# A change to a kernel

A Trainium2 kernel in raw Bass. Each change is traced through the code before it is run; then its result is given, and at the end why.

## The inputs

From the reference program:

~~~python
D_MODEL = 1024
BATCH = 1
SEQ = 1024
DEPTH = 1
NORM_EPS = 1e-6
GLA_HEADS = 4
GLA_DK = 64
GLA_DV = 128
GLA_GATE_RANK = 16
GLA_GATE_TEMP = 16.0
GLA_CHUNK = 64
GLA_KW = GLA_HEADS * GLA_DK
GLA_VW = GLA_HEADS * GLA_DV
HGRN_HEADS = 4
HGRN_DIM = 128
HGRN_CHUNK = 64
HGRN_W = HGRN_HEADS * HGRN_DIM
SSM_D_INNER = D_MODEL
SSM_HEAD_DIM = 64
SSM_HEADS = SSM_D_INNER // SSM_HEAD_DIM
SSM_GROUPS = 4
SSM_STATE = 128
SSM_CONV = 4
SSM_CHUNK = 128
SSM_CONV_DIM = SSM_D_INNER + 2 * SSM_GROUPS * SSM_STATE
N_BRANCHES = 3
MOE_GROUPS = 4
MOE_EXPERTS_PER_GROUP = 8
MOE_EXPERTS = MOE_GROUPS * MOE_EXPERTS_PER_GROUP
MOE_TOP_K = 2
MOE_FF = 512
MOE_BLOCK = 128
IN_SPLITS = (GLA_KW, GLA_KW, GLA_VW, GLA_GATE_RANK, GLA_VW,
             HGRN_W, HGRN_W, HGRN_W, HGRN_W,
             SSM_D_INNER, SSM_CONV_DIM, SSM_HEADS,
             N_BRANCHES * D_MODEL)
kernel_name = "hybrid_gla_hgrn2_ssd_hmoe"
~~~

The reference program's inputs, by name, type and shape:

~~~text
x: float32 [1, 1024, 1024]
norm1_w: float32 [1, 1024]
w_in: float32 [1, 1024, 9760]
gla_gk_up: float32 [1, 16, 256]
gla_gk_bias: float32 [1, 256]
gla_norm_w: float32 [1, 512]
hgrn_lb_logits: float32 [1, 512]
hgrn_norm_w: float32 [1, 512]
ssm_conv_w: float32 [1, 4, 2048]
ssm_conv_b: float32 [1, 2048]
ssm_dt_bias: float32 [1, 16]
ssm_a_log: float32 [1, 16]
ssm_d: float32 [1, 16]
ssm_norm_w: float32 [1, 1024]
w_br_gla: float32 [1, 512, 1024]
w_br_hgrn: float32 [1, 512, 1024]
w_br_ssm: float32 [1, 1024, 1024]
w_out: float32 [1, 1024, 1024]
norm2_w: float32 [1, 1024]
router_group_w: float32 [1, 1024, 4]
router_group_b: float32 [1, 4]
router_expert_w: float32 [1, 1024, 32]
router_expert_b: float32 [1, 32]
moe_w_gate: float32 [1, 32, 1024, 512]
moe_w_up: float32 [1, 32, 1024, 512]
moe_w_down: float32 [1, 32, 512, 1024]
final_norm_w: float32 [1024]
~~~

## The kernel

This version passes the check below. Parts that the changes do not touch are left out, as marked.

~~~python
import math
from contextlib import ExitStack
import numpy as np
import concourse.bass as bass
from concourse import mybir
F32 = mybir.dt.float32
F32R = mybir.dt.float32r
I32 = mybir.dt.int32
U32 = mybir.dt.uint32
U8 = mybir.dt.uint8
ALU = mybir.AluOpType
ACT = mybir.ActivationFunctionType
# ... lines 13 to 16 left out
CH = 128
# ... lines 18 to 65 left out
def norm1_and_decays(nc, io, dr, ident, h_hi, h_lo, w_raw, w_hi, w_lo, x_n, qk_stored):
# ... lines 67 to 73 left out
    with ExitStack() as ctx:
        sb = lambda name, shape, dt=F32: ctx.enter_context(nc.sbuf_tensor(name, shape, dt))
# ... lines 76 to 142 left out
        def _(sp):
# ... lines 144 to 183 left out
        def _(pool):
# ... lines 185 to 216 left out
        def _(act):
# ... lines 218 to 259 left out
        def _(dve):
# ... lines 261 to 308 left out
            def to_abs(q):
# ... lines 310 to 313 left out
                if q == 0:
                    own.link(nc.vector.tensor_copy(glow[:], acc[0][0:GLA_RANK, :]))
                    r = slice(DT, DT + 16)
                    nc.vector.tensor_scalar(xs[b][r, :], acc[0][r, :], dt_bias[r, :], None, ALU.add).then_inc(acc_free, 1)
                    dve.wait_ge(acc_free, 1)
                else:
                    r = slice(0, P)
# ... lines 321 to 328 left out
            for q in range(N_CHAIN):
# ... lines 330 to 337 left out
                if q == 0:
                    r = slice(DT, DT + 16)
# ... lines 340 to 353 left out
        def _(pe):
# ... lines 355 to 363 left out
            def half_tile(q, half, hi, lo):
                hs = slice(half * 512, half * 512 + 512)
                for k in range(KT):
                    if half == 0 and (q, k) in TURNS:
                        turn(TURNS[q, k])
                    for w, h in ((hi, h_hi), (hi, h_lo), (lo, h_hi)):
                        ins = nc.tensor.matmul(acc[q][:, hs], w[:, k, :], h[:, k, hs], start=k == 0 and w is hi and h is h_hi,
                                               stop=k == KT - 1 and w is lo, skip_group_check=True)
                if half:
                    ins.then_inc(mm_done, 1)
            def tile(q, hi, lo):
                for k in range(KT):
                    for w, h in ((hi, h_hi), (hi, h_lo), (lo, h_hi)):
                        for half in range(2):
                            hs = slice(half * 512, half * 512 + 512)
                            ins = nc.tensor.matmul(acc[q % 3][:, hs], w[:, k, :], h[:, k, hs],
                                                   start=k == 0 and w is hi and h is h_hi,
                                                   stop=k == KT - 1 and w is lo, skip_group_check=True)
# ... lines 382 to 385 left out
            for half in range(2):
                pe.wait_ge(h_ready, NCH // 2 * (half + 1))
                for q in range(FIRST):
                    if half == 0 and q < 2:
                        pe.wait_ge((v_split, w_split)[q], 1)
                    ws = slice((q - 1) * P, q * P)
                    half_tile(q, half, *((v_hi, v_lo) if q == 0 else (w_hi[0][:, :, ws], w_lo[0][:, :, ws])))
            def pair(i, q):
                pe.wait_ge(w_split, i + 1)
                for a in range(2):
# ... lines 396 to 399 left out
                    ws = slice(a * P, (a + 1) * P)
# ... lines 401 to 403 left out
            for g in range(GK_T):
                q = 1 + HF_T + g
                pe.wait_ge(acc_free, q - 2)
                for half in range(2):
                    hs = slice(half * 512, half * 512 + 512)
# ... lines 409 to 413 left out
def project(nc, io, dr, h_hi, h_lo, w_raw, w_hi, w_lo, l_raw, l_hi, l_lo, qk_stored, stored):
# ... lines 415 to 422 left out
    assert len(HEAD) + sum(n for _, n, _, _ in LOOPS) == 2 * PROJECT_STORES
    with ExitStack() as ctx:
        sb = lambda name, shape, dt=F32: ctx.enter_context(nc.sbuf_tensor(name, shape, dt))
# ... lines 426 to 457 left out
        def _(sp):
# ... lines 459 to 470 left out
        def _(pool):
# ... lines 472 to 488 left out
        def _(act):
# ... lines 490 to 518 left out
        def _(dve):
# ... lines 520 to 523 left out
            pairs, t0 = [(n, sum(m for _, m, _, _ in LOOPS[:q])) for q, (_, n, kind, _) in enumerate(LOOPS) if kind == "conv"][0]
# ... lines 525 to 544 left out
        def _(pe):
# ... lines 546 to 577 left out
def mixers(nc, io, dr, ident, h_hi, h_lo, l_raw, l_hi, l_lo, stored):
    LEVELS = [64 >> n for n in range(7)]
    NL = len(LEVELS)
    NE = NL + 1
    NS = NL + 2
    CT = 6
    QT = 8
    NH = GLA_HEADS + HG_HEADS
    N_PAR = 5
    HALF = P // 2
    GH = SSM_HEADS // SSM_GROUPS
    LAST = NCH - 1
    with ExitStack() as ctx:
        sb = lambda name, shape, dt=F32: ctx.enter_context(nc.sbuf_tensor(name, shape, dt))
        sem = semaphores(nc, ctx, stored)
        many = lambda n, name, shape, dt=F32: [sb(f"{name}{b}", shape, dt) for b in range(n)]
        q_in, k_in, b_in = many(2, "q_in", [P, QT, CH]), many(2, "k_in", [P, CT, CH]), many(2, "b_in", [P, CT, CH])
# ... lines 595 to 605 left out
        k_lv, q_lv = many(2, "k_lv", [P, CT * CH]), many(2, "q_lv", [P, QT * HALF])
# ... lines 607 to 613 left out
        mask_f = sb("mask_f", [P, HALF])
        mask = many(NL, "mask", [P, NH * HALF], U8)
# ... lines 616 to 620 left out
        psum = ctx.enter_context(nc.psum_tensor("psum", [P, 8, 512], F32))
        two = lambda n: psum[:, n:n + 2, :].rearrange("p a b -> p (a b)")
        sc_ps = [psum[:, 0, :], psum[:, 1, :]]
# ... lines 624 to 705 left out
        def _(sp):
# ... lines 707 to 710 left out
            def load_qk(c):
                b = c % 2
                sp.dma_start(k_in[b][:, 0:2, :], tiles(dr["qk"][256:512], c)).then_inc(qk_loaded[b], 16)
                sp.dma_start(k_in[b][:, 2:6, :], tiles(dr["k_hg"], c)).then_inc(qk_loaded[b], 16)
                gq = tiles(dr["qk"][0:256], c)
                for a in range(2):
                    r = slice(a * HALF, (a + 1) * HALF)
                    sp.dma_start(q_in[b][r, 2 * a:2 * a + 2, :], gq[r]).then_inc(qk_loaded[b], 16)
                sp.dma_start(q_in[b][:, 4:8, :], tiles(dr["silu_a"][512:1024], c)).then_inc(qk_loaded[b], 16)
# ... lines 720 to 730 left out
            def load_eb(c):
                for a in range(2):
                    sp.dma_start(eb_in[a * HALF:(a + 1) * HALF, :, :],
                                 dr["b_ssm"][a::2, c * CH:(c + 1) * CH].unsqueeze(0).to_broadcast([HALF, 8, CH])).then_inc(eb_loaded, 16)
# ... lines 735 to 752 left out
            for a in range(2):
                sp.dma_start(d_col[a * HALF:(a + 1) * HALF, :], io["ssm_d"][a::2].unsqueeze(0).to_broadcast([HALF, 8]))\
# ... lines 755 to 786 left out
        def _(pool):
            for b in range(2):
                nc.gpsimd.memset(q_in[b][:, 0:4, :], 0.0).then_inc(q_zeroed, 1)
            n = 0
            for lv, h in enumerate(LEVELS):
                nb = CH // (2 * h)
                if lv:
                    pool.wait_ge(mask_ready, lv)
# ... lines 795 to 812 left out
        def _(act):
# ... lines 814 to 835 left out
            def relative(c, lv):
                i, h = NE * c + lv, LEVELS[lv]
# ... lines 838 to 856 left out
            def body(c):
# ... lines 858 to 870 left out
                def differences(heads):
                    for h in heads:
# ... lines 873 to 895 left out
                nc.scalar.copy(flat(k_in[b][:]), mid_ps[:, 0:CT * P]).then_inc(kT_ready, 1)
# ... lines 897 to 929 left out
        def _(dve):
# ... lines 931 to 943 left out
            for b in range(2):
                own.link(nc.vector.memset(k_lv[b][:], 0.0))
            for lv in range(NL):
                dve.wait_ge(mask_sem, 3 * lv + 3)
                nc.vector.tensor_copy(mask[lv][:].rearrange("p (a h) -> p a h", h=HALF),
                                      mask_f[:].unsqueeze(1).to_broadcast([P, NH, HALF])).then_inc(mask_ready, 1)
# ... lines 950 to 953 left out
            def intra_in(c, s):
                dve.wait_ge(intra_ready, 2 * c + s + 1)
                ks = slice(4 * s, 4 * s + 4)
# ... lines 957 to 966 left out
            def dec(i):
                c, lv = divmod(i, NE)
# ... lines 969 to 971 left out
                if lv == 0:
# ... lines 973 to 976 left out
                if lv < NL:
                    h = LEVELS[lv]
# ... lines 979 to 1005 left out
            def body(c):
                b, h0 = c % 2, PREFIX + PER_CHUNK * c
                def factors(lv):
                    h, e = LEVELS[lv], ex[(NE * c + lv) % 3]
                    dve.wait_ge(e_ready, NE * c + lv + 1)
                    v = lambda x: x.rearrange("p (n w) -> p n w", w=2 * h)
                    k6 = v(flat(k_in[b][:]))
                    q8 = q_in[b][:].rearrange("p a (n w) -> p a n w", w=2 * h)
                    e6 = e[:].rearrange("p (a n w) -> p a n w", a=CT, w=2 * h)
                    ql = q_lv[lv % 2][:].rearrange("p (a n h) -> p a n h", a=QT, h=h)
                    tt(v(k_lv[lv % 2][:])[:, :, 0:h], k6[:, :, 0:h], v(e[:])[:, :, 0:h], ALU.mult)
                    tt(ql[:, 0:2], q8[:, 0:2, :, h:2 * h], e6[:, 0:2, :, h:2 * h], ALU.mult)
                    tt(ql[:, 2:8], q8[:, 2:8, :, h:2 * h], e6[:, :, :, h:2 * h], ALU.mult).then_inc(qk_ready, 1)
                def diagonal_in(a):
# ... lines 1020 to 1024 left out
                    nc.vector.copy_predicated(score[:, a * 512:(a + 1) * 512], mask_d[:], sc_ps[a]).then_inc(score_ready, 1)
                def scores_in(lv):
                    n, h = NS * c + 2 + lv, LEVELS[lv]
# ... lines 1028 to 1031 left out
                    nc.vector.copy_predicated(score[:].rearrange("p (n w) -> p n w", w=2 * h)[:, :, h:2 * h],
                                              v(mask[lv][:]), v(sc_ps[lv % 2])).then_inc(score_ready, 1)
# ... lines 1034 to 1073 left out
                factors(5)
                late(h0 + 1)
                scores_in(4)
                factors(6)
                dve.wait_ge(xT_ready, c + 1)
                tt(xdt[:], mid_ps.rearrange("p (h e) -> p h e", e=SSM_HD),
                   tok[:, c, 1, :].unsqueeze(2).to_broadcast([P, SSM_HEADS, SSM_HD]), ALU.mult).then_inc(xdt_ready, 1)
                scores_in(5)
                dec(i0 + 8)
                dve.wait_ge(e_ready, NE * c + NE)
                dve.wait_ge(qk_ready, NE * c + NL)
                tt(k_in[b][:], k_in[b][:], ex[(NE * c + NL) % 3][:].rearrange("p (a t) -> p a t", t=CH), ALU.mult).then_inc(qk_ready, 1)
                dve.wait_ge(eb6_ready, c + 1)
                tt(q_in[b][:, 0:2, :], q_in[b][:, 0:2, :], b_in[b][:, 0:2, :], ALU.mult)
                tt(q_in[b][:, 2:8, :], q_in[b][:, 2:8, :], b_in[b][:], ALU.mult).then_inc(q_dec_ready, 1)
                scores_in(6)
                dve.wait_ge(wexp_ready, c + 1)
                dve.wait_ge(cbm_ready, c + 1)
                w4 = wmat[:].rearrange("p (g r) t -> p g r t", r=GH)
                tt(w4, w4, cbm[:].unsqueeze(2).to_broadcast([P, SSM_GROUPS, GH, CH]), ALU.mult).then_inc(w_ready, 1)
                if c:
                    ssm_out(c - 1)
                dec(i0 + 9)
                dec(i0 + 10)
                late(h0 + 2)
                dve.wait_ge(small_ready, c + 1)
                dve.wait_ge(inter_ready, c + 1)
                if c:
                    dve.wait_ge(yb_ready, c)
                tt(yt[:], inter_ps.rearrange("p (k t) -> p k t", t=CH), eb_in[:], ALU.mult).then_inc(inter_used, 1)
                late(h0 + 3)
                dve.wait_ge(upd_ready, c + 1)
                own.link(tt(state[:], state[:], b_in[b][:, :, CH - 1:CH].to_broadcast([P, CT, P]), ALU.mult))
                tt(state[:], state[:], mid_ps[:, 0:CT * P].rearrange("p (a e) -> p a e", e=P), ALU.add).then_inc(state_ready, 1)
                dve.wait_ge(inter_used, c + 1)
                intra_in(c, 0)
            project_stored(dve)
            for i in range(3):
                dec(i)
            late(1)
            for c in range(NCH):
                if c == 1:
                    dve.wait_ge(par_in, 16 * N_PAR)
                body(c)
            intra_in(LAST, 1)
            x_in_sum(LAST)
            z_gated(LAST)
            gla_hgrn_out(LAST)
            for h in range(PREFIX + PER_CHUNK * NCH - 1, LATE_H):
                late(h)
            ssm_out(LAST)
        @block.tensor
        def _(pe):
            at = [0]
            def fill(n):
                for _ in range(n):
                    h, i = divmod(at[0], LATE_MM)
                    at[0] += 1
                    t, half, k, q = h // 2, h % 2, i // 3, i % 3
                    bank = late_bank(h)
                    if i == 0:
                        if t >= 2:
                            pe.wait_ge(l_split, t - 1)
                        before = [g for g in range(h) if late_bank(g) == bank]
                        if before:
                            pe.wait_ge(l_evicted, before[-1] + 1)
                        if bank == 0:
                            pe.wait_ge(inter_used, NCH)
                    w, x = ((l_hi, h_hi), (l_hi, h_lo), (l_lo, h_hi))[q]
                    ins = nc.tensor.matmul(psum[:, bank, :], w[t % 2][:, k, :], x[:, k, half * 512:half * 512 + 512],
                                           start=i == 0, stop=i == LATE_MM - 1, skip_group_check=True)
                    if i == LATE_MM - 1:
                        ins.then_inc(l_done, 1)
            SLOT = LATE_MM // 3
            def heads():
                for h in range(GLA_HEADS):
                    yield h, h // 2 + 2 * (h % 2), h // 2, slice(HALF * (h % 2), HALF * (h % 2) + HALF)
                for h in range(HG_HEADS):
                    yield GLA_HEADS + h, 4 + h, 2 + h, slice(0, P)
            def level(c, lv):
# ... lines 1154 to 1163 stand in the diff
                pe.wait_ge(qk_loaded[b], 80 * turns(c))
# ... lines 1165 to 1174 stand in the diff
                pe.wait_ge(o_used, c + 1)
                for g in range(SSM_GROUPS):
                    ins = nc.tensor.matmul(o_ps[:, g * 256:(g + 1) * 256], bT[:, g, :], xdt[:, g * GH:(g + 1) * GH, :], start=True, stop=True)
                ins.then_inc(hupd_ready, 1)
            def ssm_means(c):
                pe.wait_ge(sq2_ready, c + 1)
                pe.wait_ge(ms_read, c + 1)
                s2 = yb.rearrange("p (g a) t -> p a g t", a=2)
                for a in range(2):
                    ins = nc.tensor.matmul(mid_ps[:, 0:512], mean_b[:], s2[:, a], start=a == 0, stop=a == 1)
                ins.then_inc(ms2_ready, 1)
            def intra(c, s):
                if s == 0:
                    pe.wait_ge(w_ready, c + 1)
                    pe.wait_ge(bT_ready, c + 1)
                else:
                    pe.wait_ge(intra_used, 2 * c + 1)
                for h in range(s * 8, s * 8 + 8):
                    r = slice(HALF * (h % 2), HALF * (h % 2) + HALF)
                    k = h // 2 - 4 * s
                    ins = nc.tensor.matmul(ssm_ps[r, k * CH:(k + 1) * CH], xdt[:, h, :], wmat[:, h, :], start=True, stop=True,
                                           skip_group_check=True)
                ins.then_inc(intra_ready, 1)
            def body(c):
                b = c % 2
                diagonal(c)
                if c:
                    intra(c - 1, 1)
                fill(SLOT)
                level(c, 0)
                fill(SLOT)
                level(c, 1)
                fill(SLOT)
                level(c, 2)
                pe.wait_ge(bc_loaded, 16 * (c + 1))
                if c:
                    pe.wait_ge(intra_used, 2 * c)
                else:
                    pe.wait_ge(tok_ready, 1)
                for g in range(SSM_GROUPS):
                    ins = nc.tensor.matmul(ssm_ps[:, g * CH:(g + 1) * CH], bc_in[:, g, :], bc_in[:, 4 + g, :], start=True, stop=True)
                ins.then_inc(cb_ready, 1)
                fill(SLOT)
                level(c, 3)
                if c:
                    ssm_state(c - 1)
                fill(SLOT)
                if c:
                    ssm_means(c - 1)
                pe.wait_ge(cbm_ready, c + 1)
                for g in range(SSM_GROUPS):
                    ins = nc.tensor.transpose(ssm_ps[:, g * P:(g + 1) * P], bc_in[:, g, :], ident[:])
                ins.then_inc(bT_ps_ready, 1)
                fill(SLOT)
                level(c, 4)
                fill(SLOT)
                pe.wait_ge(x_loaded, 16 * (c + 1))
                if c:
                    pe.wait_ge(ms2_read, c)
                for k in range(8):
                    ins = nc.tensor.transpose(mid_ps[:, k * P:(k + 1) * P], x_in[:, k, :], ident[:])
                ins.then_inc(xT_ready, 1)
                fill(SLOT)
                level(c, 5)
                fill(SLOT)
                level(c, 6)
                fill(2 * SLOT)
                pe.wait_ge(qk_ready, NE * c + NE)
                pe.wait_ge(xdt_ready, c + 1)
                for a in range(CT):
                    ins = nc.tensor.transpose(mid_ps[:, a * P:(a + 1) * P], k_in[b][:, a, :], ident[:])
                ins.then_inc(kT_ps_ready, 1)
                fill(SLOT)
                pe.wait_ge(v_loaded, 16 * (c + 1))
                pe.wait_ge(q_dec_ready, c + 1)
                pe.wait_ge(score_ready, NS * c + NS)
                if c:
                    pe.wait_ge(state_ready, c)
                    pe.wait_ge(hst_ready, c)
                for h, qa, a, r in heads():
                    nc.tensor.matmul(o_ps[:, h * CH:(h + 1) * CH], v_in[:, h, :], score[:, h * CH:(h + 1) * CH], start=True, stop=False)
                    ins = nc.tensor.matmul(o_ps[:, h * CH:(h + 1) * CH], state[:, a, :], q_in[b][:, qa, :], start=False, stop=True)
# ... lines 1257 to 1264 left out
                for h, qa, a, r in heads():
                    ins = nc.tensor.matmul(mid_ps[r, a * P:(a + 1) * P], k_in[b][:, a, r], v_in[:, h, :], start=True, stop=True,
                                           skip_group_check=True)
# ... lines 1268 to 1301 left out
def merge_and_route(nc, io, dr, ident, w_raw, y_raw, recs, recs_in):
# ... lines 1303 to 1319 left out
    with ExitStack() as ctx:
        sb = lambda name, shape, dt=F32: ctx.enter_context(nc.sbuf_tensor(name, shape, dt))
# ... lines 1322 to 1350 left out
        psum = ctx.enter_context(nc.psum_tensor("mpsum", [P, 8, 512], F32))
# ... lines 1352 to 1425 left out
        def _(sp):
# ... lines 1427 to 1517 left out
        def _(pool):
# ... lines 1519 to 1550 left out
        def _(act):
# ... lines 1552 to 1651 left out
        def _(dve):
# ... lines 1653 to 1663 left out
            def rest_y(p):
                dve.wait_ge(y_hi_ready, p + 1)
                q = p % PIECES
                ks = slice(q * PK, (q + 1) * PK)
# ... lines 1668 to 1731 left out
            def places(i):
# ... lines 1733 to 1743 left out
                for pick, (o1, ix, r, w) in enumerate(((oh1, i1, r1, w1), (oh2, i2, r2, w2))):
                    cs = slice(c0, c0 + n)
# ... lines 1746 to 1831 left out
        def _(pe):
# ... lines 1833 to 1886 left out
            def out_piece(p):
# ... lines 1888 to 1890 left out
                for c in OUT0:
                    if p == 0 and c != HC - 1:
                        pe.wait_ge(merged_ready, DM - 1 if c == 0 else DM)
                    for k in (2 * p, 2 * p + 1):
                        pe.wait_ge(merged_ready, k + 1)
                        for q, (m, w) in enumerate(((m_hi, hi), (m_hi, lo), (m_lo, hi))):
                            for half in range(2):
                                at = (k - 2 * p) * D + half * 512
                                ins = nc.tensor.matmul(psum[:, out_bank(c) + half, :], m[:, k, c * CH:(c + 1) * CH], w[:, at:at + 512],
                                                       start=k == 0 and q == 0, stop=k == KT - 1 and q == 2, skip_group_check=True)
# ... lines 1901 to 1948 left out
def experts_first_slabs(nc, io, dr, ident, dn_raw, gu_raw, x2_kept, x2_tail, final_w, recs, recs_in, todo, todo_in, pairs, pairs_in):
    LAST = N_EXPERTS - 1
    FK = FF // P
    with ExitStack() as ctx:
        sb = lambda name, shape, dt=F32: ctx.enter_context(nc.sbuf_tensor(name, shape, dt))
        sem = semaphores(nc, ctx, [recs_in])
        many = lambda n, name, shape, dt=F32: [sb(f"{name}{b}", shape, dt) for b in range(n)]
# ... lines 1956 to 2001 left out
        def _(sp):
# ... lines 2003 to 2040 left out
        def _(pool):
# ... lines 2042 to 2067 left out
        def _(act):
# ... lines 2069 to 2073 left out
            def down(e, p):
# ... lines 2075 to 2080 left out
                raw, hi, _ = down_buffers(e, p)
# ... lines 2082 to 2116 left out
        def _(dve):
# ... lines 2118 to 2151 left out
        def _(pe):
# ... lines 2153 to 2158 left out
            def down(e):
                pe.wait_ge(hT_split, e + 1)
                wait_past(pe, y_ready, e)
                for p in range(DN):
                    pe.wait_ge(dn_ready, DN * e + (p + 1))
                    _, hi, lo = down_buffers(e, p)
                    for k in range(DK):
                        for q, (h, w) in enumerate(((hT_hi, hi), (hT_hi, lo), (hT_lo, hi))):
                            for half in range(2):
                                hs = slice(half * 512, half * 512 + 512)
# ... lines 2169 to 2200 left out
def experts_further_slabs(nc, io, dr, ident, todo, todo_in, pairs, pairs_in):
    FK = FF // P
    with ExitStack() as ctx:
        sb = lambda name, shape, dt=F32: ctx.enter_context(nc.sbuf_tensor(name, shape, dt))
# ... lines 2205 to 2248 left out
        def _(sp):
# ... lines 2250 to 2262 left out
        def _(pool):
# ... lines 2264 to 2287 left out
        def _(act):
# ... lines 2289 to 2298 left out
        def _(dve):
# ... lines 2300 to 2306 left out
        def _(pe):
            def body(n, place, expert):
# ... lines 2309 to 2323 left out
                for k in range(FK):
                    for half in range(2):
                        hs = slice(half * 512, half * 512 + 512)
# ... lines 2327 to 2329 left out
def finish(nc, out, ident, x2, final_w, todo_in, pairs, pairs_in):
    ON_PE = (1, 3, 4, 6)
    with ExitStack() as ctx:
        sb = lambda name, shape, dt=F32: ctx.enter_context(nc.sbuf_tensor(name, shape, dt))
# ... lines 2334 to 2348 left out
        def _(sp):
# ... lines 2350 to 2354 left out
        def _(pe):
            for n, c in enumerate(ON_PE):
                pe.wait_ge(pairs_in[c], 16)
                for half in range(2):
                    hs = slice(half * 512, half * 512 + 512)
# ... lines 2360 to 2363 left out
        def _(dve):
# ... lines 2365 to 2386 left out
        def _(act):
# ... lines 2388 to 2395 left out
def build(nc, io, out):
    dr = {name: nc.dram_tensor(f"s_{name}", shape, dt).ap() for name, shape, dt in (
# ... lines 2398 to 2411 left out
    with ExitStack() as ctx:
# ... lines 2413 to 2426 left out
        many = lambda n, name, shape: [ctx.enter_context(nc.sbuf_tensor(f"{name}{b}", shape, F32, side="right")) for b in range(n)]
# ... lines 2428 to 2442 left out
def kernel(**inputs):
# ... lines 2444 to 2447 left out
    def tiles(w, k):
        e, rows, cols = w.shape
# ... lines 2450 to 2461 left out
    io = {name: nc.dram_tensor(name, a.shape, mybir.dt.from_np(a.dtype), kind="ExternalInput").ap() for name, a in layer.items()}
# ... lines 2463 to 2466 left out
~~~

## The check

Each version is built for the chip and then run in the instruction-level simulator with its race detector on. The run must end, and the outputs must be finite and agree with the reference within bounds. A version can fail by a data race, a semaphore race, a deadlock, NaN or inf, wrong values, a read of memory that it has not written, or a refusal by the build. The simulator fills memory that was never written with NaN and refuses most reads of bytes that still belong to an earlier tile.

## Change 1, to the kernel above

~~~diff
--- before.py
+++ after.py
@@ -1154,10 +1154,14 @@
                 pe.wait_ge(qk_ready, NE * c + lv + 1)
                 pe.wait_ge(score_ready, NS * c + lv + 1)
                 ql = q_lv[lv % 2][:].rearrange("p (a n) -> p a n", n=HALF)
+                out = sc_ps[lv % 2].rearrange("p (a n) -> p a n", n=HALF)
                 for a in range(CT):
                     n, q2 = (2 * a, ql[:, a:4:2, :]) if a < 2 else (a + 2, ql[:, a + 2:a + 3, :])
-                    ins = nc.tensor.matmul(sc_ps[lv % 2][:, n * HALF:(n + q2.shape[1]) * HALF], k_lv[lv % 2][:, a * CH:(a + 1) * CH],
-                                           q2, start=True, stop=True)
+                    for s in range(2 if lv else 1):
+                        r = slice(s * HALF, (s + 1) * HALF)
+                        w = slice(s * (HALF // 2), (s + 1) * (HALF // 2)) if lv else slice(0, HALF)
+                        ins = nc.tensor.matmul(out[r, n:n + q2.shape[1], w], k_lv[lv % 2][:, a * CH + s * HALF:a * CH + (s + 1) * HALF],
+                                               q2[:, :, w], start=True, stop=True, skip_group_check=True)
                 ins.then_inc(sc_ready, 1)
             def diagonal(c):
                 b = c % 2
@@ -1165,10 +1169,12 @@
                 if c:
                     pe.wait_ge(inter_used, c)
                 for half in range(2):
-                    for h, qa, a, r in heads():
+                    for h, qa, a, _ in heads():
                         if h // 4 == half:
-                            ins = nc.tensor.matmul(sc_ps[half][:, (h % 4) * CH:(h % 4 + 1) * CH], k_in[b][:, a, :], q_in[b][:, qa, :],
-                                                   start=True, stop=True)
+                            for s in range(2):
+                                r = slice(s * HALF, (s + 1) * HALF)
+                                ins = nc.tensor.matmul(sc_ps[half][r, (h % 4) * CH + s * HALF:(h % 4) * CH + (s + 1) * HALF],
+                                                       k_in[b][:, a, r], q_in[b][:, qa, r], start=True, stop=True, skip_group_check=True)
                     ins.then_inc(sc_ready, 1)
             def ssm_state(c):
                 pe.wait_ge(xw_ready, c + 1)
~~~

### Trace

**1. The diff, hunk by hunk.**
- Hunk 1, `level(c, lv)`: adds the view `out` of `sc_ps[lv % 2]` (PSUM bank 0 or 1) as [128, 8, 64]. Each matmul over 128 key tokens × 64 query columns becomes two of 64 key tokens × 32 columns (one of 64 × 64 at level 0). It reads `k_lv`, `q_lv`; semaphore `sc_ready`.
- Hunk 2, `diagonal(c)`: the 128 × 128 product per head becomes its two 64 × 64 diagonal blocks. It reads `k_in[b]`, `q_in[b]`; banks 0 and 1; `sc_ready`.
- Both add `skip_group_check=True`. No wait, increment or buffer is added or removed.

**2. Level shapes.** `ql` is [128, 8, 64]. At a = 0, `ql[:, 0:4:2, :]` takes tiles 0 and 2, with n = 0; a = 1 takes tiles 1 and 3, with n = 2; a = 2 takes tile 4, n = 4; a = 5 takes tile 7, n = 7.
For lv = 1, s = 1: r = 64:128 and w = 32:64. `out[64:128, 0:2, 32:64]` is [64, 2, 32], the moving operand is [128, 2, 32], and the stationary operand is `k_lv[:, 64:128]`, 64 columns. Sizes agree, 64 elements against 64. For a = 5 the stationary slice ends at 5·128 + 128 = 768 = CT·CH, which is in range.
For lv = 0 only s = 0 runs, with w = 0:64: `out[0:64, n:n+2, :]` against [128, 2, 64]. This agrees too.

**3. Are the needed scores still computed?** A level of width h pairs key tokens [2hm, 2hm+h) with queries [2hm+h, 2hm+2h), held in compressed columns [hm, hm+h), because `ql` takes `q8[..., h:2 * h]` block by block.
At lv = 1, h = 32: block 0 is keys 0:32 with columns 0:32; block 1 is keys 64:96 with columns 32:64. Half s = 0 supplies rows 0:64 with columns 0:32, and s = 1 supplies rows 64:128 with columns 32:64.
At lv = 3, h = 8: m = 4 has keys 64:72 and columns 32:40, inside s = 1; m = 3 has keys 48:56 and columns 24:32, inside s = 0. At lv = 6, h = 1: m = 63 has key 126 and column 63, again s = 1. Every block with 2h ≤ 64 lies in one half.
At lv = 0, h = 64, the only block is keys 0:64 with columns 0:64, exactly the one matmul.

**4. Could the mask select a part no longer written?** The construction of `mask_f` is left out. The buffers constrain it: `tt(v(k_lv[lv % 2][:])[:, :, 0:h], ...)` leaves other columns as they were, and they can hold factors of an earlier level, or of the previous chunk. In chunk 1, `k_lv[0]` at tokens 64:128 holds leftovers of levels 2, 4 and 6 when level 0 runs. The unchanged kernel computed those products and gave right values, so its mask must reject rows 64:128 at level 0. Columns of another block carry wrong decays and must be rejected likewise. The selected entries are those of step 3.

**5. Diagonal.** The seven levels cover every pair with key before query. `diagonal` multiplies `k_in` and `q_in` without decays, which is right only for key = query. Those entries lie in blocks [0:64, 0:64] and [64:128, 64:128] of a head, and both are written: for h = 5, s = 1, half is 1, with rows 64:128 and columns 128+64 to 256 of bank 1. `mask_d` is left out, but it cannot select off-diagonal entries without wrong decays.
The name `r` from `heads()` becomes `_`, and the new `r` slices tokens in `k_in[b][:, a, r]`. Contraction still runs over 128 partitions. GLA heads rely on zeros in `q_in` tiles 0 to 3, filled by `memset(q_in[b][:, 0:4, :], 0.0)` and loaded in half the rows, so that is intact.

**6. Is the operand form legal?** Output partitions start at 0 or 64 with 64 stationary columns. `intra` already issues `ssm_ps[r, ...]` with `xdt[:, h, :]`, also fp32, K = 128 and M = 64. Every output stays in one 2 KiB bank. The stepped output [2, 32] moves only along the free dimension; the Trainium skill's PSUM page lists non-contiguous patterns as slow, not as illegal.

**7. Do the new starts clear a neighbour's sum?** `start=True` clears written-bits of the bank on the touched quadrants. Each matmul here is a whole group with `stop=True`, and nothing accumulates later into its columns. The bits cleared belong to finished groups, whose data remains.

**8. Order and counts.** In `level`, `ins` ends as a = 5 with the last s, so one increment per level. In `diagonal`, one per half. Totals stay 2 + 7 = 9 = NS per chunk. The Trainium skill's TensorE page says matmuls complete in program order, so the increment on the last covers both column tiles. These are column tiles with K = 128, not different row tiles, so sharing a bank is allowed.
Overwrite guards: level 0 waits `score_ready` ≥ 9c + 1, after bank 0's diagonal was read; level 1 waits 9c + 2; level 2 waits 9c + 3, after level 0's read. `diagonal` at c > 0 waits `inter_used` ≥ c.

**9. What do the readers now see in the unwritten parts?** `copy_predicated(..., mask_d[:], sc_ps[a])` and `v(sc_ps[lv % 2])` still read all 512 columns of all 128 rows. In chunk 0, after `diagonal(0)`, rows 0:64 × columns 64:128 and rows 64:128 × columns 0:64 of each head have no visible write inside `mixers`. `fill` takes bank 0 only after `inter_used` reaches NCH.
Is this a read of memory never written? PSUM is physical, and the earlier phases ran matmuls on it: `acc[q][:, hs]` in `norm1_and_decays` covers several two-bank accumulators with full 128-column weights, and `project` follows. So banks 0 and 1 probably hold finite old sums, though the placement lines are left out.
If some bytes were still NaN, a predicated copy discards them under a zero mask, and no arithmetic touches them. The remaining risk is a refusal of the read itself, because the bytes were last written under an earlier tensor's name. These are plain `psum_tensor` allocations, with no tile release in the printed code. This is open, not certain.

**10. Later chunks.** From chunk 1, the off-blocks hold earlier scores or inter-chunk outputs of banks written in `mixers`, whose reads are ordered by `inter_used`. They are finite and rejected by the masks. Level 0 leaves rows 64:128 of bank 0 as the diagonal left them, also rejected.

**11. Weighing.** Coverage, shapes, counts and order all hold. The riskiest access is chunk 0's whole-bank read by `copy_predicated`, whose unwritten quarters hold old PSUM contents; the mask operand closes it for values. A refusal of that read (G) is the main way to fail. The forecast is a pass, with that reservation.

Verdict before the run: it passes the check (chance of passing: 64 in 100).

### Result

The version read memory that it had not written, or went out of bounds.

~~~text
RuntimeError: Attempt to read data for psum tensor psum (id: 7) accessed memory that's potentially conflicting with
  - ps0 (line 431, 
~~~

## Trying a fix

Step 9 found this fault, left open there. The cut message names `psum` (id 7) as read and `ps0`, line 431 in `project`, as conflicting. Chunk 0's narrowed `diagonal` leaves banks 0 and 1 partly unclaimed; one full write before the first `copy_predicated` must claim them.

~~~diff
--- before.py
+++ after.py
@@ -1172,7 +1172,7 @@
                     for h, qa, a, _ in heads():
                         if h // 4 == half:
-                            for s in range(2):
-                                r = slice(s * HALF, (s + 1) * HALF)
-                                ins = nc.tensor.matmul(sc_ps[half][r, (h % 4) * CH + s * HALF:(h % 4) * CH + (s + 1) * HALF],
+                            for s in range(2 if c else 1):
+                                r = slice(s * HALF, (s + 1) * HALF) if c else slice(0, CH)
+                                ins = nc.tensor.matmul(sc_ps[half][r, (h % 4) * CH + r.start:(h % 4) * CH + r.stop],
                                                        k_in[b][:, a, r], q_in[b][:, qa, r], start=True, stop=True, skip_group_check=True)
                     ins.then_inc(sc_ready, 1)
~~~

In chunk 0 four heads times 128 columns fill all 512 columns and 128 rows of each bank before `sc_ready` rises, so every later whole-bank read meets bytes written under `psum`. Later chunks and all levels keep the narrow blocks. Increments stay at nine per chunk, and no space is added. The remaining risk is a second fault that the refusal hid, such as a left-out mask selecting a skipped part; the unchanged kernel's stale columns make that unlikely. Chance of passing: 89 in 100.

The patched version passed the check.

The run confirms that one full write of banks 0 and 1 in chunk 0 removes the refusal; the patched version was not run on a chip. The patch cures the fault and adds no wait. It gives up the narrowed diagonal in chunk 0 only. Narrowing the operands of `copy_predicated` to the written blocks may be another place to mend; it was not run. That the named `ps0` bytes lie in banks 0 and 1 is inferred.

## Why change 1 failed

The rule comes from the check: most reads under a new tensor of bytes last written under an earlier one are refused, here that of `copy_predicated`, whatever a mask later discards. Before the change, the full 128 × 128 diagonal products gave `mixers` its own data in both banks ahead of the first whole-bank read.

A chip has no such check and would likely give right values: the PSUM page says data persists and an unwritten byte keeps its old value, and the mask must reject those entries. That the masks reject them is inferred from the unchanged kernel, since the lines that build the masks are left out. No chip run shows this.

The trace in hindsight. Step 9 found the right read in the right chunk and then discounted it. It said "banks 0 and 1 probably hold finite old sums" and noted plain allocations "with no tile release in the printed code", leaving a refusal "open, not certain". The check's own text answers this: the simulator "refuses most reads of bytes that still belong to an earlier tile". `mixers` enters its own `psum` in an `ExitStack`, and `psum` spans all eight banks, so any bytes left from an earlier phase fall under it. Old finite sums are therefore the refused case, and NaN was the wrong worry.

Step 9's mask argument concerns values; the read happens over the whole operand before the mask matters. Step 11 repeated it by saying the mask "closes it for values" and still forecast a pass.

The shapes in step 2, the coverage in step 3 and the count in step 8, 2 + 7 = 9 increments per chunk, are sound. Step 5's coverage and step 10 also stand, since the patched version keeps the narrow blocks for later chunks and passes.

To carry over. When a change narrows the writes into a PSUM bank but leaves a whole-bank read, check for the first trip that every byte of the read was written under that same tensor; a predicate mask does not excuse the read from this simulator's ownership check.
